# Sharing the low-part split of the query-latent norm between GpSimd and VectorE, with GpSimd's `w_v_up` weight split moved ahead of it

A Trainium2 kernel in raw Bass, reviewed for correctness before it was run.

## The reference

~~~python
import jax, jax.numpy as jnp
from jax import lax
import numpy as np
D_MODEL = 1024
BATCH = 1
SEQ = 1024
DEPTH = 1
DEC_BATCH = 8
DEC_SEQ = 4
PAST_LEN = 4096
PAGE_SIZE = 128
N_HEADS = 8
QK_NOPE = 64
QK_ROPE = 32
V_DIM = 64
Q_LORA = 384
KV_LORA = 256
CONV_DIM = 512
CONV_WIDTH = 31
D_FF = 2816
N_MEM = 256
MEM_HEADS = 4
MEM_HEAD_DIM = D_MODEL // MEM_HEADS
ROPE_BASE = 10000.0
EPS = 1e-6
QUERY_BLOCK = 128
NEG_INF = -1e30
ATTN_SCALE = (QK_NOPE + QK_ROPE) ** -0.5
MEM_SCALE = MEM_HEAD_DIM ** -0.5
D_IN = Q_LORA + KV_LORA + QK_ROPE + 2 * CONV_DIM
D_MIX = N_HEADS * V_DIM + CONV_DIM
kernel_name = 'hymba_mla_conformer_macaron_decoder_step'
def rmsnorm(x, g):
    xf = x.astype(jnp.float32)
    y = xf * lax.rsqrt(jnp.mean(xf * xf, axis=-1, keepdims=True) + EPS)
    return (y * g.astype(jnp.float32)).astype(x.dtype)
def layernorm(x, g, b):
    xf = x.astype(jnp.float32)
    mu = jnp.mean(xf, axis=-1, keepdims=True)
    var = jnp.mean(jnp.square(xf - mu), axis=-1, keepdims=True)
    y = (xf - mu) * lax.rsqrt(var + EPS) * g.astype(jnp.float32) + b.astype(jnp.float32)
    return y.astype(x.dtype)
def rope(x, pos):
    half = QK_ROPE // 2
    inv = ROPE_BASE ** (-jnp.arange(half, dtype=jnp.float32) / half)
    ang = pos.astype(jnp.float32)[:, None] * inv[None, :]
    shp = (pos.shape[0],) + (1,) * (x.ndim - 3) + (half,)
    cos = jnp.cos(ang).reshape(shp)
    sin = jnp.sin(ang).reshape(shp)
    xf = x.astype(jnp.float32)
    x1, x2 = xf[..., :half], xf[..., half:]
    return jnp.concatenate([x1 * cos - x2 * sin, x2 * cos + x1 * sin], axis=-1).astype(x.dtype)
def swiglu_ffn(x, g, w_gate, w_up, w_down):
    h = rmsnorm(x, g)
    return (jax.nn.silu(h @ w_gate) * (h @ w_up)) @ w_down
def mixer_project(x, pos, mix_norm, w_in, q_norm, w_q_up, kv_norm, w_k_up):
    B, T = x.shape[:2]
    z = rmsnorm(x, mix_norm) @ w_in
    cq, ckv, kr, uc = jnp.split(z, [Q_LORA, Q_LORA + KV_LORA, Q_LORA + KV_LORA + QK_ROPE], axis=-1)
    q = (rmsnorm(cq, q_norm) @ w_q_up).reshape(B, T, N_HEADS, QK_NOPE + QK_ROPE)
    q_nope, q_rope = q[..., :QK_NOPE], rope(q[..., QK_NOPE:], pos)
    q_lat = jnp.einsum('bthd,chd->bthc', q_nope, w_k_up)
    c_kv = rmsnorm(ckv, kv_norm)
    k_rope = rope(kr, pos)
    a, gt = jnp.split(uc, 2, axis=-1)
    u = a * jax.nn.sigmoid(gt)
    return q_lat, q_rope, c_kv, k_rope, u
def mla_attend(q_lat, q_rope, q_pos, segs):
    B, Q = q_lat.shape[:2]
    blk = QUERY_BLOCK if Q % QUERY_BLOCK == 0 else Q
    nb = Q // blk
    def to_blocks(a):
        return jnp.moveaxis(a.reshape((B, nb, blk) + a.shape[2:]), 1, 0)
    def one_block(args):
        ql, qr, qp = args
        scores = []
        for c, kr, kp in segs:
            s = (jnp.einsum('bqhc,btc->bhqt', ql, c)
                 + jnp.einsum('bqhr,btr->bhqt', qr, kr)).astype(jnp.float32) * ATTN_SCALE
            scores.append(jnp.where(kp[None, :] <= qp[:, None], s, NEG_INF))
        p = jax.nn.softmax(jnp.concatenate(scores, axis=-1), axis=-1).astype(ql.dtype)
        out = None
        off = 0
        for c, _, kp in segs:
            n = kp.shape[0]
            part = jnp.einsum('bhqt,btc->bqhc', p[..., off:off + n], c)
            out = part if out is None else out + part
            off += n
        return out
    o = lax.map(one_block, (to_blocks(q_lat), to_blocks(q_rope), q_pos.reshape(nb, blk)))
    return jnp.moveaxis(o, 0, 1).reshape(B, Q, N_HEADS, KV_LORA)
def conv_module(u_ext, conv_w, conv_b, ln_g, ln_b):
    y = lax.conv_general_dilated(u_ext, conv_w[:, None, :].astype(u_ext.dtype), window_strides=(1,),
                                 padding='VALID', dimension_numbers=('NWC', 'WIO', 'NWC'),
                                 feature_group_count=CONV_DIM) + conv_b
    return jax.nn.silu(layernorm(y, ln_g, ln_b))
def mix_output(o_lat, u_ext, w_v_up, conv_w, conv_b, ln_g, ln_b, w_out):
    B, T = o_lat.shape[:2]
    mla_o = jnp.einsum('bqhc,chv->bqhv', o_lat, w_v_up).reshape(B, T, N_HEADS * V_DIM)
    conv_o = conv_module(u_ext, conv_w, conv_b, ln_g, ln_b)
    return jnp.concatenate([mla_o, conv_o], axis=-1) @ w_out
def memory_kv(mem, mem_norm, w_mk, w_mv):
    B = mem.shape[0]
    mn = rmsnorm(mem, mem_norm)
    mk = (mn @ w_mk).reshape(B, N_MEM, MEM_HEADS, MEM_HEAD_DIM)
    mv = (mn @ w_mv).reshape(B, N_MEM, MEM_HEADS, MEM_HEAD_DIM)
    return mk, mv
def cross_attend(x, cross_norm, w_cq, mk, mv, w_co):
    B, T = x.shape[:2]
    q = (rmsnorm(x, cross_norm) @ w_cq).reshape(B, T, MEM_HEADS, MEM_HEAD_DIM)
    s = jnp.einsum('bthd,bmhd->bhtm', q, mk.astype(q.dtype)).astype(jnp.float32) * MEM_SCALE
    p = jax.nn.softmax(s, axis=-1).astype(q.dtype)
    o = jnp.einsum('bhtm,bmhd->bthd', p, mv.astype(q.dtype)).reshape(B, T, D_MODEL)
    return o @ w_co
def setup_inputs(seed: int = 0) -> dict:
    key = jax.random.key(seed)
    keys = iter(jax.random.split(key, 48))
    f32 = jnp.float32
    def nrm(shape, scale=1.0):
        return jax.random.normal(next(keys), shape, f32) * scale
    def gain(n):
        return 1.0 + nrm((DEPTH, n), 0.01)
    n_pages = PAST_LEN // PAGE_SIZE
    n_used = DEC_BATCH * n_pages
    n_phys = (n_used * 5) // 4
    perm = jax.random.permutation(next(keys), n_phys)
    page_table = perm[:n_used].reshape(DEC_BATCH, n_pages).astype(jnp.int32)
    inp = {}
    inp['x_prompt'] = nrm((BATCH, SEQ, D_MODEL))
    inp['x_sample'] = nrm((DEC_BATCH, DEC_SEQ, D_MODEL))
    inp['mem_prompt'] = nrm((BATCH, N_MEM, D_MODEL))
    inp['cache_kv_latent'] = nrm((DEPTH, n_phys, PAGE_SIZE, KV_LORA))
    inp['cache_k_rope'] = nrm((DEPTH, n_phys, PAGE_SIZE, QK_ROPE))
    inp['state_conv'] = nrm((DEPTH, DEC_BATCH, CONV_WIDTH - 1, CONV_DIM), 0.5)
    inp['cache_mem_k'] = nrm((DEPTH, DEC_BATCH, N_MEM, MEM_HEADS, MEM_HEAD_DIM))
    inp['cache_mem_v'] = nrm((DEPTH, DEC_BATCH, N_MEM, MEM_HEADS, MEM_HEAD_DIM))
    inp['page_table'] = page_table
    inp['ffn1_norm'] = gain(D_MODEL)
    inp['ffn1_w_gate'] = nrm((DEPTH, D_MODEL, D_FF), D_MODEL ** -0.5)
    inp['ffn1_w_up'] = nrm((DEPTH, D_MODEL, D_FF), D_MODEL ** -0.5)
    inp['ffn1_w_down'] = nrm((DEPTH, D_FF, D_MODEL), D_FF ** -0.5)
    inp['mix_norm'] = gain(D_MODEL)
    inp['w_in'] = nrm((DEPTH, D_MODEL, D_IN), D_MODEL ** -0.5)
    inp['q_norm'] = gain(Q_LORA)
    inp['w_q_up'] = nrm((DEPTH, Q_LORA, N_HEADS * (QK_NOPE + QK_ROPE)), Q_LORA ** -0.5)
    inp['kv_norm'] = gain(KV_LORA)
    inp['w_k_up'] = nrm((DEPTH, KV_LORA, N_HEADS, QK_NOPE), KV_LORA ** -0.5)
    inp['w_v_up'] = nrm((DEPTH, KV_LORA, N_HEADS, V_DIM), KV_LORA ** -0.5)
    inp['conv_w'] = nrm((DEPTH, CONV_WIDTH, CONV_DIM), CONV_WIDTH ** -0.5)
    inp['conv_b'] = nrm((DEPTH, CONV_DIM), 0.01)
    inp['conv_ln_g'] = gain(CONV_DIM)
    inp['conv_ln_b'] = nrm((DEPTH, CONV_DIM), 0.01)
    inp['w_out'] = nrm((DEPTH, D_MIX, D_MODEL), D_MIX ** -0.5)
    inp['cross_norm'] = gain(D_MODEL)
    inp['mem_norm'] = gain(D_MODEL)
    inp['w_cq'] = nrm((DEPTH, D_MODEL, D_MODEL), D_MODEL ** -0.5)
    inp['w_mk'] = nrm((DEPTH, D_MODEL, D_MODEL), D_MODEL ** -0.5)
    inp['w_mv'] = nrm((DEPTH, D_MODEL, D_MODEL), D_MODEL ** -0.5)
    inp['w_co'] = nrm((DEPTH, D_MODEL, D_MODEL), D_MODEL ** -0.5)
    inp['ffn2_norm'] = gain(D_MODEL)
    inp['ffn2_w_gate'] = nrm((DEPTH, D_MODEL, D_FF), D_MODEL ** -0.5)
    inp['ffn2_w_up'] = nrm((DEPTH, D_MODEL, D_FF), D_MODEL ** -0.5)
    inp['ffn2_w_down'] = nrm((DEPTH, D_FF, D_MODEL), D_FF ** -0.5)
    inp['final_norm'] = 1.0 + nrm((D_MODEL,), 0.01)
    return inp
def reference(x_prompt, x_sample, mem_prompt, cache_kv_latent, cache_k_rope, state_conv,
              cache_mem_k, cache_mem_v, page_table,
              ffn1_norm, ffn1_w_gate, ffn1_w_up, ffn1_w_down,
              mix_norm, w_in, q_norm, w_q_up, kv_norm, w_k_up, w_v_up,
              conv_w, conv_b, conv_ln_g, conv_ln_b, w_out,
              cross_norm, mem_norm, w_cq, w_mk, w_mv, w_co,
              ffn2_norm, ffn2_w_gate, ffn2_w_up, ffn2_w_down, final_norm):
    xp, xs = x_prompt, x_sample
    T = xp.shape[1]
    Bd, Td = xs.shape[:2]
    pos_p = jnp.arange(T, dtype=jnp.int32)
    pos_s = PAST_LEN + jnp.arange(Td, dtype=jnp.int32)
    pos_past = jnp.arange(PAST_LEN, dtype=jnp.int32)
    kvl_p, kr_p, cs_p, mk_p, mv_p = [], [], [], [], []
    kvl_s, kr_s, cs_s = [], [], []
    for l in range(DEPTH):
        xp = xp + 0.5 * swiglu_ffn(xp, ffn1_norm[l], ffn1_w_gate[l], ffn1_w_up[l], ffn1_w_down[l])
        xs = xs + 0.5 * swiglu_ffn(xs, ffn1_norm[l], ffn1_w_gate[l], ffn1_w_up[l], ffn1_w_down[l])
        q_lat, q_rope, c_kv, k_rope, u = mixer_project(
            xp, pos_p, mix_norm[l], w_in[l], q_norm[l], w_q_up[l], kv_norm[l], w_k_up[l])
        o_lat = mla_attend(q_lat, q_rope, pos_p, ((c_kv, k_rope, pos_p),))
        u_ext = jnp.pad(u, ((0, 0), (CONV_WIDTH - 1, 0), (0, 0)))
        xp = xp + mix_output(o_lat, u_ext, w_v_up[l], conv_w[l], conv_b[l],
                             conv_ln_g[l], conv_ln_b[l], w_out[l])
        kvl_p.append(c_kv)
        kr_p.append(k_rope)
        cs_p.append(u_ext[:, -(CONV_WIDTH - 1):])
        q_lat, q_rope, c_new, kr_new, u = mixer_project(
            xs, pos_s, mix_norm[l], w_in[l], q_norm[l], w_q_up[l], kv_norm[l], w_k_up[l])
        past_c = cache_kv_latent[l][page_table].reshape(Bd, PAST_LEN, KV_LORA).astype(c_new.dtype)
        past_kr = cache_k_rope[l][page_table].reshape(Bd, PAST_LEN, QK_ROPE).astype(kr_new.dtype)
        o_lat = mla_attend(q_lat, q_rope, pos_s,
                           ((past_c, past_kr, pos_past), (c_new, kr_new, pos_s)))
        u_ext = jnp.concatenate([state_conv[l].astype(u.dtype), u], axis=1)
        xs = xs + mix_output(o_lat, u_ext, w_v_up[l], conv_w[l], conv_b[l],
                             conv_ln_g[l], conv_ln_b[l], w_out[l])
        kvl_s.append(c_new)
        kr_s.append(kr_new)
        cs_s.append(u_ext[:, -(CONV_WIDTH - 1):])
        mk, mv = memory_kv(mem_prompt, mem_norm[l], w_mk[l], w_mv[l])
        xp = xp + cross_attend(xp, cross_norm[l], w_cq[l], mk, mv, w_co[l])
        xs = xs + cross_attend(xs, cross_norm[l], w_cq[l], cache_mem_k[l], cache_mem_v[l], w_co[l])
        mk_p.append(mk)
        mv_p.append(mv)
        xp = xp + 0.5 * swiglu_ffn(xp, ffn2_norm[l], ffn2_w_gate[l], ffn2_w_up[l], ffn2_w_down[l])
        xs = xs + 0.5 * swiglu_ffn(xs, ffn2_norm[l], ffn2_w_gate[l], ffn2_w_up[l], ffn2_w_down[l])
    y_prompt = rmsnorm(xp, final_norm)
    y_sample = rmsnorm(xs, final_norm)
    return (y_prompt, y_sample,
            jnp.stack(kvl_p), jnp.stack(kr_p), jnp.stack(cs_p), jnp.stack(mk_p), jnp.stack(mv_p),
            jnp.stack(kvl_s), jnp.stack(kr_s), jnp.stack(cs_s))
_drawn_inputs = setup_inputs
def setup_inputs(seed=0):
    import zlib
    import numpy as np
    out = dict(_drawn_inputs(seed))
    spreads = {}
    factors = {'cache_kv_latent': 3.28,
     'cache_k_rope': 6.067,
     'ffn1_norm': 8.0,
     'mix_norm': 5.098,
     'q_norm': 8.0,
     'kv_norm': 16.64,
     'conv_b': 26.522,
     'conv_ln_g': 64.0,
     'conv_ln_b': 64.0,
     'cross_norm': 26.112,
     'mem_norm': 17.115,
     'ffn2_norm': 46.841,
     'final_norm': 34.561}
    for name, (base, spread) in spreads.items():
        noise = np.random.default_rng([zlib.crc32(name.encode()), seed]).standard_normal(out[name].shape)
        drawn = base * np.exp(spread * noise) if base else spread * noise
        out[name] = __import__('jax').numpy.asarray(drawn.astype(out[name].dtype))
    for name, factor in factors.items():
        out[name] = (out[name] * factor).astype(out[name].dtype)
    return out
~~~

## The kernel before

This version passed the check below.

Parts that the change does not touch are left out, as marked.

~~~python
from contextlib import ExitStack
import numpy as np
import concourse.bass as bass
from concourse import mybir
F32 = mybir.dt.float32
F32R = mybir.dt.float32r
I32 = mybir.dt.int32
ALU = mybir.AluOpType
ACT = mybir.ActivationFunctionType
AX_X = mybir.AxisListType.X
P = 128
D_MODEL = 1024
SEQ = 1024
DEC_BATCH = 8
DEC_SEQ = 4
PAST_LEN = 4096
PAGE = 128
N_HEADS = 8
QK_NOPE = 64
QK_ROPE = 32
QK = QK_NOPE + QK_ROPE
V_DIM = 64
Q_LORA = 384
KV_LORA = 256
CONV_DIM = 512
CONV_WIDTH = 31
D_FF = 2816
N_MEM = 256
MEM_HEADS = 4
MEM_HEAD_DIM = D_MODEL // MEM_HEADS
ROPE_BASE = 10000.0
EPS = 1e-6
NEG_INF = -1e30
ATTN_SCALE = QK ** -0.5
MEM_SCALE = MEM_HEAD_DIM ** -0.5
NS = DEC_BATCH * DEC_SEQ
T = SEQ + NS
NTT = 3
TT = T // NTT
KC = D_MODEL // P
QT = SEQ // P
PAST = CONV_WIDTH - 1
FF_CHUNKS = D_FF // P
FF_GROUPS = (6, 5)
FF_ROUNDS = FF_CHUNKS // sum(FF_GROUPS)
N_PAGES = PAST_LEN // PAGE
ROW_KEYS = 16
ROWS = PAGE // ROW_KEYS
HALF_PAGES = P // ROWS
HALVES = N_PAGES // HALF_PAGES
UNITS = DEC_BATCH * HALVES
SLOTS = 5
US = PAST + SEQ + DEC_BATCH * (PAST + DEC_SEQ)
U_S0 = PAST + SEQ
U_FFN = 2 * FF_CHUNKS + KC * FF_ROUNDS * len(FF_GROUPS)
U_WIN = U_FFN
U_KV = U_WIN + 14
U_OUT = U_KV + 2
U_CQ = U_OUT + KC
U_CO = U_CQ + KC
U_FFN2 = U_CO + KC
U_ALL = U_FFN2 + U_FFN
G_FFN1, G_MIX, G_CROSS, G_MEM, G_FFN2, G_FINAL = (8 * i for i in range(6))
G_Q = 48
G_KV = 51
G_CONVB = 53
G_LNG = 57
G_LNB = 61
N_G = 65
C_IDENT = 0
C_ONES = 128
C_CMASK = 256
C_ROT = 384
C_SEL = C_ROT + P
C_SMASK = C_SEL + P
C_RMASK = C_SMASK + DEC_BATCH * NS
C_FOLD = C_RMASK + DEC_BATCH
C_ROW = C_FOLD + P
C_COS = -(-(C_ROW + 1) // 8) * 8
C_SIN = C_COS + T
N_C = C_SIN + T
# ... lines 82 to 123 left out
def hybrid_layer(nc, a, o):
    ctx = ExitStack()
    with ctx:
# ... lines 127 to 168 left out
        GMAX = max(FF_GROUPS)
# ... lines 170 to 193 left out
        XS = x_off + 4 * 9 * (KV_LORA + QK_ROPE) + 8704 + 4 * T
# ... lines 195 to 223 left out
        SLOT = 4 * ROW_KEYS * KV_LORA
# ... lines 225 to 273 left out
        RING = 7
# ... lines 275 to 277 left out
        ps = ctx.enter_context(nc.psum_tensor("ps", [P, 8, 512], F32))
        sems = {}
        def sem(name):
            if name not in sems:
                sems[name] = ctx.enter_context(nc.semaphore(name))
# ... lines 283 to 290 left out
        def wait_apart(eng, s, value):
            eng.wait_ge(s, value)
            eng.nop(nofuse=True)
        def product(pe, out, slot, c0, m, hi, lo, start, stop, first_of_unit=False):
            mm = pe.matmul(out, w_hi[:, slot, c0:c0 + m], hi, start=start, stop=False)
            if first_of_unit:
# ... lines 297 to 308 left out
        CS_DMAS = 2 + DEC_BATCH
        (u_sig, u_mul, st_dve, krot_mm, kr_done, kvt_pe, kvt_act, cs_act, ns_done,
         k_mm, k_act, v_mm, v_dve) = (
            sem(n) for n in ("u_sig", "u_mul", "st_dve", "krot_mm_and_st_pe", "kr_done", "kvt_pe_krs_mm_and_cst_pe", "kvt_act",
                             "cst_act", "ns_done", "k_mm", "k_act", "v_mm", "v_dve"))
        st_pe, krs_mm, cs_mmx = (krot_mm, NTT), (kvt_pe, QT + 1), (kvt_pe, QT + 2)
# ... lines 315 to 318 left out
        x_keep = nc.dram_tensor("x_keep", (P, KC * T), F32, kind="Internal").ap()
        (wkt_pe, wkt_act, ql_mm, ql_done, turned_pe, turned_act, sc_mm, mx_done, mx_mm, nmr_done, nmb_done,
         dexp_done, dpt_mm, dpt_act, dpt_dve, dsums, pv_done, ob_done, ot_mm, ol_done, cvs) = (
            sem(n) for n in ("wkt_pe", "wkt_act", "ql_mm", "ql_done", "keys_turned", "keys_taken",
                             "scores_mm", "maxima", "maxima_turned_and_spread", "row_maxima", "biases", "dexp_done",
                             "dp_turned", "dp_taken_act", "dp_taken_dve", "dsums_and_recips", "dpv_done",
                             "o_scaled", "o_folded", "ol_done", "conv_steps"))
        (vup_done, mixh_pe, mixh_act, mixh_dve, lm_mm, lmu, lsub, lsq, lv_mm, lrt, lsc, lsilu, lhi, ln_lo) = (
            sem(n) for n in ("vup_done", "vup_mm_and_mixh_pe", "mixh_act", "mixh_dve", "ln_mean_mm", "ln_mu", "ln_sub",
# ... lines 328 to 335 left out
        X_HALVES = 2 * QT
# ... lines 337 to 343 left out
        SETS = [(t, range(h0, h0 + n)) for t in range(QT) for n in [4 if t < 2 else 2 if t < 4 else 1]
                for h0 in range(0, N_HEADS, n)]
        SET_HEADS = [sum(len(hs) for _, hs in SETS[:i]) for i in range(len(SETS) + 1)]
        SET_TURNS = [-(-(t + 1) * len(hs) // 4) for t, hs in SETS]
        TURNS_BEFORE = [sum(SET_TURNS[:i]) for i in range(len(SETS) + 1)]
        AT_TOTAL = 2 * QT
        QG = [(True, r, tt) for r in range(2) for tt in range(NTT)] + [(False, i, tt) for i in range(4) for tt in range(NTT)]
        Q_EV = [sum(1 if rope else 2 for rope, _, _ in QG[:i]) for i in range(len(QG) + 1)]
        ROPE_DMAS = 2 * N_HEADS
# ... lines 353 to 380 left out
        CONV_TOTAL = 4 * (CONV_WIDTH + 1)
        TURNS = 9
        TURN_OF = [(0, 0), (0, 1), (0, 2), (0, 3), None, (1, 0), (1, 1), (1, 2), (1, 3)]
# ... lines 384 to 391 left out
        X_STEPS = 2 * QT
        ring_in = [(mem_w_in[0], 16 * KC), (mem_w_in[1], 16 * KC), (pages_in, 16 * HALF_PAGES), (gains_in_d, 16 * 12),
                   (ropes_in, 16 * ROPE_DMAS), (x_landed[0], 16 * 3), (x_landed[1], 16 * 2)]
        def x_stat(kind, j):
            return small[:, 16 + 8 * kind + 2 * (j % 4):18 + 8 * kind + 2 * (j % 4)]
        def ring_ready(g):
            return ring_in[g % RING][0], ring_in[g % RING][1] + 16 * (g // RING + 1)
        def ring_used(g):
            b, c = g // 4, g % 4
            return (ckt_pe, 4 * b + 2 * c + 2) if c < 2 else (cpv_done, 2 * b + c - 1)
        xo_hi, xo_lo = ([x[:, 0:4, SEQ:T].rearrange("p (h c) n -> p c h n", c=2) for x in pair]
                        for pair in ((h_hi, hx_hi), (h_lo, hx_lo)))
        norm_ends = [0, 0, 0]
        class Norm:
            s_sq, s_ms, s_rt, s_rs, s_xn, s_hi, s_lo = (
                sem("norm_" + s) for s in ("squares", "sums", "roots", "recips", "scaled", "hi", "lo"))
            def __init__(self, n, width, g0, tiles, nt, src, hi, lo, by_plane, second):
                self.second = second
                self.n, self.width, self.g0, self.tiles, self.nt = n, width, g0, tiles, nt
                self.src, self.hi, self.lo = src, hi, lo
                self.of, self.ot, self.oh = norm_ends
                norm_ends[0] += n * len(tiles)
                norm_ends[1] += len(tiles)
                norm_ends[2] += n * len(tiles)
                self.split_order = ([(tt, k) for k in range(n) for tt in range(NTT)] if by_plane else
                                    [(tt, k) for tt in range(NTT) for k in range(n)])
            def scaled_all(self):
                return self.s_xn, self.of + self.n * len(self.tiles)
            def split_planes(self, k):
                return self.s_lo, self.oh + max(i for i, (_, kk) in enumerate(self.split_order) if kk <= k) + 1
            def split_all(self):
                return self.s_lo, self.oh + len(self.split_order)
            def squares(self, act, tt):
                c0, w = self.tiles[tt]
                for k in range(self.n):
                    i = self.of + tt * self.n + k
                    sq = tt * self.n + k
                    if sq >= 3 or self.second:
                        act.wait_ge(self.s_ms, max(i - 2, self.of))
                    act.activation(self.nt["sq"][:, sq % 3, 0:w], self.src(k, c0, w), ACT.Square).then_inc(self.s_sq, 1)
            def root(self, act, tt):
                act.wait_ge(self.s_ms, self.of + (tt + 1) * self.n)
                if tt >= 2 or self.second:
                    act.wait_ge(self.s_rs, self.ot + max(tt - 1, 0))
                w = self.tiles[tt][1]
                act.activation(self.nt["rt"][:, tt % 2, 0:w], ps[:, 6 + tt % 2, 0:w], ACT.Sqrt,
                               bias=epsc[:, 0:1], scale=1.0 / self.width).then_inc(self.s_rt, 1)
            def highs(self, act):
                for tt, k in self.split_order:
                    c0, w = self.tiles[tt]
                    act.wait_ge(self.s_xn, self.of + tt * self.n + k + 1)
                    act.activation(self.hi(k, c0, w), self.src(k, c0, w), ACT.Copy).then_inc(self.s_hi, 1)
            def sum(self, pe, tt):
                w = self.tiles[tt][1]
                if tt >= 2:
                    pe.wait_ge(self.s_rt, self.ot + tt - 1)
                for k in range(self.n):
                    i = tt * self.n + k
                    pe.wait_ge(self.s_sq, self.of + i + 1)
                    pe.matmul(ps[:, 6 + tt % 2, 0:w], ones, self.nt["sq"][:, i % 3, 0:w],
                              start=(k == 0), stop=(k == self.n - 1)).then_inc(self.s_ms, 1)
            def lows(self, pool):
                for i, (tt, k) in enumerate(self.split_order):
                    c0, w = self.tiles[tt]
                    pool.wait_ge(self.s_hi, self.oh + i + 1)
                    pool.tensor_tensor(self.lo(k, c0, w), self.src(k, c0, w), self.hi(k, c0, w).bitcast(F32),
                                       ALU.subtract).then_inc(self.s_lo, 1)
            def scale(self, dve):
                for tt, (c0, w) in enumerate(self.tiles):
                    if tt >= 2 or self.second:
                        dve.wait_ge(self.s_xn, self.of + max(tt - 1, 0) * self.n)
                    dve.wait_ge(self.s_rt, self.ot + tt + 1)
                    dve.reciprocal(self.nt["rs"][:, tt % 2, 0:w], self.nt["rt"][:, tt % 2, 0:w]).then_inc(self.s_rs, 1)
                    dve.wait_ge(self.s_rs, self.ot + tt + 1)
                    for k in range(self.n):
                        y = self.src(k, c0, w)
                        dve.scalar_tensor_tensor(out=y, in0=y, scalar=gains[:, self.g0 + k:self.g0 + k + 1],
                                                 in1=self.nt["rs"][:, tt % 2, 0:w], op0=ALU.mult, op1=ALU.mult).then_inc(self.s_xn, 1)
        TILES = [(t * TT, TT) for t in range(NTT)]
        class LateNorm:
            s_sq, s_ms, s_rt, s_rs, s_acc, s_hi, s_lo = (Norm.s_sq, Norm.s_ms, Norm.s_rt, Norm.s_rs, Norm.s_xn,
                                                         Norm.s_hi, Norm.s_lo)
            def __init__(self, g0, nt, hi, lo, early=True, split=True):
                self.g0, self.nt, self.rs, self.hi, self.lo, self.early = g0, nt, nt["rs"], hi, lo, early
                self.of, self.ot = norm_ends[:2]
                norm_ends[0] += KC * NTT
                norm_ends[1] += NTT
                if split:
                    self.splits_follow()
            def splits_follow(self):
                self.oh = norm_ends[2]
                norm_ends[2] += KC * NTT
            def split_done(self, tt, k=KC - 1):
                return self.s_lo, self.oh + (NTT * k + tt + 1 if self.early else KC * tt + k + 1)
            def planes(self, pe, tt, k):
                if k == 0:
# ... lines 488 to 490 left out
            def product(self, pe, out, s, k, tt):
                self.planes(pe, tt, k)
                return product(pe, out, s, k * P, P, self.hi(k, tt * TT, TT), self.lo(k, tt * TT, TT), k == 0, k == KC - 1,
                               tt == 0 and k == 0)
            def factors(self, tt):
# ... lines 496 to 527 left out
            def high(self, act, tt, k):
                act.activation(self.hi(k, tt * TT, TT), x_res[:, k, tt * TT:(tt + 1) * TT], ACT.Copy,
                               scale=gains[:, self.g0 + k:self.g0 + k + 1]).then_inc(self.s_hi, 1)
            def low(self, dve, tt, k):
                dve.wait_ge(self.s_hi, self.oh + (NTT * k + tt + 1 if self.early else KC * tt + k + 1))
                dve.scalar_tensor_tensor(
                    out=self.lo(k, tt * TT, TT), in0=x_res[:, k, tt * TT:(tt + 1) * TT],
                    scalar=gains[:, self.g0 + k:self.g0 + k + 1], in1=self.hi(k, tt * TT, TT).bitcast(F32),
                    op0=ALU.mult, op1=ALU.subtract).then_inc(self.s_lo, 1)
            def roots(self, act):
                for tt in range(NTT):
# ... lines 539 to 585 left out
        FF_SIZES = [(sum(FF_GROUPS[:i]), n) for i, n in enumerate(FF_GROUPS)]
        FF_SPAN = sum(FF_GROUPS)
        DN_ROUND = len(FF_GROUPS) * KC
        U_ROUND = 2 * FF_SPAN + DN_ROUND
        class FFN:
            gate_done, up_done, down_done, gate_scaled, silu_done, mul_done, ghi_done, g_ready, x_ready = (
                sem("ffn_" + s) for s in ("gate", "up", "down", "gate_scaled", "silu", "mul", "ghi", "glo", "xres"))
            CHUNKS = NTT * FF_CHUNKS
            DOWNS = NTT * DN_ROUND * FF_ROUNDS
            def __init__(self, nth, u0, norm, nxt, wg, wu, wd):
                self.u0, self.wg, self.wu, self.wd = u0, wg, wu, wd
                self.oc, self.od, self.nth = nth * self.CHUNKS, nth * self.DOWNS, nth
                self.norm, self.nxt = norm, nxt
            def done(self):
                return self.x_ready, 2 * NTT + self.od + self.DOWNS
            def first_load(self, sp, s):
                w = (self.wg, self.wu)[s].rearrange("(k p) f -> p k f", p=P)
                sp.dma_start(w_raw[:, s, :].rearrange("p (k f) -> p k f", k=KC), w[:, :, 0:P]).then_inc(w_landed[s], 16)
            def loads(self, sp, first):
                def unit(n, slot, dst, src, free):
                    if not free:
                        sp.wait_ge(w_split, n - 1)
                    sp.dma_start(dst, src).then_inc(w_landed[slot], 16)
                wgr = self.wg.rearrange("(k p) f -> p k f", p=P)
                wur = self.wu.rearrange("(k p) f -> p k f", p=P)
# ... lines 611 to 625 left out
            def pe(self, pe, opening=None):
                for r in range(FF_ROUNDS):
                    for gi, (c0, n) in enumerate(FF_SIZES):
                        u_g = self.u0 + r * U_ROUND + 2 * c0 + gi * KC
                        def chunk_products(c, sums=False):
                            chunk = r * FF_SPAN + c0 + c
                            for s, done in enumerate((self.gate_done, self.up_done)):
# ... lines 633 to 635 left out
                                for tt in range(NTT):
                                    pe.wait_ge(self.x_ready, downs + s * (tt + 1))
                                    pe.wait_ge((self.gate_scaled, self.mul_done)[s], self.oc + NTT * chunk + tt + 1)
                                    for k in range(KC):
                                        mm = self.norm.product(pe, ps[:, NTT * s + tt, 0:TT], s, k, tt)
                                    mm.then_inc(done, 1)
                                if sums:
                                    self.norm.sums_after(pe, s)
# ... lines 644 to 699 left out
            def free_at_first(self, dve):
                dve.nop().then_inc(self.gate_scaled, NTT)
                dve.nop().then_inc(self.mul_done, NTT)
                dve.nop().then_inc(self.x_ready, 2 * NTT)
            def dve(self, dve):
                rs = self.norm.rs
                for r in range(FF_ROUNDS):
                    for gi, (c0, n) in enumerate(FF_SIZES):
                        def gated_chunk(c, recips=False):
# ... lines 709 to 717 left out
                            def g_low(tt):
                                dve.wait_ge(self.ghi_done, self.oc + NTT * chunk + tt + 1)
                                dve.tensor_tensor(g_lo[:, bass.ds(c, 1), tt * TT:(tt + 1) * TT], gated[:, tt:tt + 1, :],
                                                  g_hi[:, bass.ds(c, 1), tt * TT:(tt + 1) * TT].bitcast(F32),
                                                  ALU.subtract).then_inc(self.g_ready, 1)
                            for tt in range(NTT):
                                dve.wait_ge(self.up_done, self.oc + NTT * chunk + tt + 1)
# ... lines 725 to 768 left out
        class OutProjection:
            mm_done, taken = sem("linear_mm"), sem("linear_taken")
            BLOCKS = 2 * KC
            def __init__(self, nth, name, u0, nxt, hi, lo):
                self.nxt, self.u0, self.o, self.hi, self.lo = nxt, u0, nth * NTT * self.BLOCKS, hi, lo
                self.w = a[name][0].rearrange("(k p) f -> p k f", p=P)
# ... lines 775 to 787 left out
            def first_block(self, pe, mb, ready):
                pe.wait_ge(w_split, self.u0 + mb // 2 + 1)
                for tt in range(NTT):
                    for done, value in ready(tt):
                        pe.wait_ge(done, value)
                    self.block(pe, 0, mb, mb // 2 % 2, mb % 2, tt)
            def second_blocks(self, pe, ready):
                with pe.Fori(0, 2) as m:
                    for s in range(2):
                        pe.wait_ge(w_split, self.u0 + 4 + 2 * m + s + 1)
                        for q in range(2):
                            for tt in range(NTT):
                                for done, value in ready(tt):
                                    pe.wait_ge(done, value)
                                self.block(pe, 1, 4 * m + 2 * s + q, s, q, tt)
            def first_add(self, dve, mb):
# ... lines 804 to 845 left out
        TOK = [(t * P, P) for t in range(QT)] + [(SEQ, NS)]
        LAST_TOK = [((tt + 1) * TT - 1) // P for tt in range(NTT)]
        X_TURNS = [0, 1, 2, 3, 4, 5, 8, 6, 7]
        X_BANKS = {0: (6, 7), 1: (2, 5), 2: (1, 4), 3: (6, 7), 4: (2, 5), 5: (1, 4), 8: (6, 7), 6: (2, 5), 7: (6, 7)}
        X_AFTER = {3: 0, 4: 1, 5: 2, 8: 3, 6: 4, 7: 8}
        X_OF_WINDOW = [(0, 1, 2), (3, 4, 5), (8, 6, 7)]
        X_LOADS = [((0,), x_parts[0]), ((1,), x_parts[1]), ((2,), x_parts[2]), ((3, 4), x_parts[3]), ((5, 6), x_parts[4]), ((8,), x_landed[1]),
# ... lines 853 to 857 left out
        def _(sp):
            sp.dma_start(ident, a["const"][:, C_IDENT:C_IDENT + P]).then_inc(const_in, 16)
            for n, (tiles, landed) in enumerate(X_LOADS):
# ... lines 861 to 863 left out
                else:
                    sp.dma_start(x_in[:, i:i + len(tiles), :],
                                 a["x_prompt"][0, i * P:(i + len(tiles)) * P, :].rearrange("(t p) d -> p t d", p=P)).then_inc(landed, 16)
                if n < 2:
                    ffn1.first_load(sp, n)
# ... lines 869 to 878 left out
            for m, cols in enumerate([0, P, 2 * P, 3 * P, 4 * P, KR0]):
                sp.wait_ge(w_split, U_WIN + m - 1)
                sp.dma_start(dst[m % 2], wr[:, :, cols:cols + P]).then_inc(w_landed[m % 2], 16)
                if m == 1:
                    sp.wait_ge(*ffn1.done())
                    sp.dma_start(x_keep, x_res[:, :, :].rearrange("p k t -> p (k t)")).then_inc(x_moved, 16)
            with sp.Fori(0, 4) as j:
# ... lines 886 to 890 left out
            for s, name in enumerate(("w_k_up", "w_v_up")):
                sp.wait_ge(w_split, U_KV + s - 1)
                sp.dma_start(w_raw[:, s, :].rearrange("p (k f) -> p k f", k=2),
                             a[name][0].rearrange("(k p) h d -> p k (h d)", p=P)).then_inc(w_landed[s], 16)
            for k in range(3):
                if k < 2:
                    sp.wait_ge(w_split, U_KV + k + 1)
                else:
                    sp.wait_ge(wq_split, 4)
                sp.dma_start(w_raw[:, k % 2, 0:N_HEADS * QK], a["w_q_up"][0, k * P:(k + 1) * P, :]).then_inc(wq_landed[k % 2], 16)
            sp.wait_ge(z_mm, 14 * NTT)
            sp.wait_ge(kr_done, NTT)
            sp.wait_ge(*q_n.split_planes(0))
            for h in range(N_HEADS):
                sp.dma_start(k_all[QK_NOPE:QK, h, :], kr_f[QK_NOPE:QK, 0:SEQ]).then_inc(ropes_in, 16)
# ... lines 906 to 947 left out
            def ring_load(g):
                b, c = g // 4, g % 4
                src = a["cache_mem_k" if c < 2 else "cache_mem_v"][0, b].rearrange("(t p) h d -> t p (h d)", p=P)[c % 2]
                sp.dma_start(ring[g % RING][:, :], src).then_inc(ring_in[g % RING][0], 16)
            sp.wait_ge(w_split, U_CO)
            for g in range(5):
# ... lines 954 to 978 left out
        def _(pool):
            pool.memset(epsc[:, :], EPS).then_inc(eps_in, 1)
            def split(m, s, first=False, w=1024):
                n = 2 * m + s
                pool.wait_ge(w_landed[s], 16 * (m + 1))
                if not first:
                    wait_apart(pool, w_used, n)
                pool.tensor_copy(w_hi[:, s, 0:w], w_raw[:, s, 0:w]).then_inc(w_hi_done, 1)
                low_part(m, s, w)
            def low_part(m, s, w=1024):
                pool.wait_ge(w_hi_done, 2 * m + s + 1)
                pool.tensor_tensor(w_lo[:, s, 0:w], w_raw[:, s, 0:w], w_hi[:, s, 0:w].bitcast(F32),
                                   ALU.subtract).then_inc(w_split, 1)
            split(0, 0, True)
            split(0, 1, True)
            with pool.Fori(1, U_KV // 2) as m:
                split(m, 0)
                split(m, 1)
            pool.wait_ge(kvt_pe, QT + 1)
            pool.wait_ge(ns_done, 1)
            kv_n.lows(pool)
            split(U_KV // 2, 0)
            q_n.lows(pool)
            split(U_KV // 2, 1)
            pool.wait_ge(u_mul, 20)
            for k in range(3):
                raw = w_raw[:, k % 2, 0:N_HEADS * QK]
                pool.wait_ge(wq_landed[k % 2], WQ_LANDED[k % 2] + 16 * (k // 2 + 1))
                raw = raw.rearrange("p (h c) -> p h c", c=QK)
                parts = [(raw[:, :, c0:c1], *(x[:, k, N_HEADS * c0:N_HEADS * c1].rearrange("p (h c) -> p h c", h=N_HEADS)
                                             for x in (wq_hi, wq_lo))) for c0, c1 in ((0, QK_NOPE), (QK_NOPE, QK))]
                for src, hi, _ in parts:
                    pool.tensor_copy(hi, src).then_inc(wq_split, 1)
                for n, (src, hi, lo) in enumerate(parts):
                    pool.wait_ge(wq_split, 4 * k + n + 1)
                    pool.tensor_tensor(lo, src, hi.bitcast(F32), ALU.subtract).then_inc(wq_split, 1)
            pool.wait_ge(rows_done, 1)
            for h in range(UNITS):
                if h == 0:
                    pool.wait_ge(qp_mm, len(QG))
                elif h == 1:
                    pool.wait_ge(at_o, AT_TOTAL)
                elif h == SLOTS - 1:
                    pool.wait_ge(ql_mm, 2)
                elif h >= SLOTS:
# ... lines 1024 to 1031 left out
            with pool.Fori(U_OUT // 2, U_CO // 2) as m:
                split(m, 0)
                split(m, 1)
            pool.wait_ge(csc_mm, DEC_BATCH)
            pool.wait_ge(*ring_used(27))
            with pool.Fori(U_CO // 2, U_ALL // 2) as m:
                split(m, 0)
                split(m, 1)
        @block.tensor
        def _(pe):
            def x_turned(i):
                c0, w = TOK[i]
                pe.wait_ge(*next((landed, 16) for tiles, landed in X_LOADS if i in tiles))
                if i in X_AFTER:
                    pe.wait_ge(*x_taken(X_AFTER[i]))
# ... lines 1047 to 1099 left out
            def kv_turned(i):
                c0, w = TOK[i]
                if i == 0:
                    pe.wait_ge(q_n.s_rt, q_n.ot + NTT)
                    pe.wait_ge(*kv_n.scaled_all())
                if i >= 2:
# ... lines 1106 to 1118 left out
            def between(n):
# ... lines 1120 to 1130 left out
                elif n == 7:
                    pe.wait_ge(kv_n.s_rt, kv_n.ot + NTT)
                    q_n.sum(pe, 0)
                    q_n.sum(pe, 1)
                elif n == 8:
                    q_n.sum(pe, 2)
                elif 12 <= n <= 12 + QT:
                    kv_turned(n - 12)
# ... lines 1139 to 1158 left out
            pe.wait_ge(*kv_n.split_all())
            pe.wait_ge(w_split, U_KV + 1)
            for i in range(N_HEADS):
                if i >= 4:
# ... lines 1163 to 1168 left out
            pe.wait_ge(u_mul, 20)
            pe.wait_ge(st_dve, 8)
            for k in range(4):
                mm = pe.transpose(ps[0:PAST, 6, k * P:(k + 1) * P], uy[:, 1 + k, SEQ:SEQ + PAST], ident)
            mm.then_inc(cs_mmx[0], 1)
            pe.wait_ge(un_done, 4)
            for k in range(4):
                mm = pe.transpose(ps[0:NS, 7, k * P:(k + 1) * P], u_new[:, k, :], ident)
            mm.then_inc(cs_mmx[0], 1)
            pe.wait_ge(w_split, U_KV + 2)
            for t in range(QT):
                if t >= 2:
                    pe.wait_ge(v_dve, t - 1)
                for k in range(2):
                    hi, lo = (x[:, k, t * P:(t + 1) * P] for x in (ckv_hi, ckv_lo))
                    w = [x[:, 1, k * 512:(k + 1) * 512] for x in (w_hi, w_lo)]
                    mm = pe.matmul(ps[:, 4 + t % 2, :], hi, w[0], start=(k == 0), stop=False)
                    if t == 0 and k == 0:
                        mm.then_inc(w_used, 1)
                    pe.matmul(ps[:, 4 + t % 2, :], lo, w[0], start=False, stop=False)
                    mm = pe.matmul(ps[:, 4 + t % 2, :], hi, w[1], start=False, stop=(k == 1))
                mm.then_inc(v_mm, 1)
            pe.wait_ge(*q_n.split_all())
            pe.wait_ge(k_act, 2 * N_HEADS)
            pe.wait_ge(v_dve, QT)
            pe.wait_ge(cs_act, 2)
            pe.wait_ge(wq_split, 12)
            def q_group(i):
                rope, n, tt = QG[i]
                if i >= 6:
                    pe.wait_ge(q_ev, Q_EV[i - 5])
                for k in range(3):
                    hi, lo = cq_hi[:, k, tt * TT:(tt + 1) * TT], cq_low(k, tt * TT, TT)
                    c0 = N_HEADS * QK_NOPE + n * P if rope else n * P
                    w = [x[:, k, c0:c0 + P] for x in (wq_hi, wq_lo)]
                    out = ps[:, i % 6, 0:TT]
                    pe.matmul(out, w[0], hi, start=(k == 0), stop=False)
                    pe.matmul(out, w[0], lo, start=False, stop=False)
                    mm = pe.matmul(out, w[1], hi, start=False, stop=(k == 2))
                mm.then_inc(qp_mm, 1)
            def q_rotated(i):
                r, tt = QG[i][1:]
                if i >= 2:
                    pe.wait_ge(rp_a, i - 1)
                pe.wait_ge(q_ev, Q_EV[i + 1])
# ... lines 1214 to 1605 left out
        def _(act):
# ... lines 1607 to 1622 left out
            mix_n.roots(act)
            act.nop().then_inc(u_sig, NTT)
            def sigmoids(j):
                for tt in range(NTT):
# ... lines 1627 to 1663 left out
            for i in range(N_HEADS):
                if i == N_HEADS - 2:
                    act.wait_ge(*q_n.split_planes(0))
                act.wait_ge(k_mm, i + 1)
                for n in range(2):
# ... lines 1669 to 1681 left out
            for i, (rope, n, tt) in enumerate(QG):
# ... lines 1683 to 1687 left out
                if n == 0 and tt == 0:
                    act.wait_ge(kv_stored, 16 * 4)
                    act.wait_ge(cs_stored, 16 * CS_DMAS)
                    act.wait_ge(st_dve, 8)
                    act.wait_ge(ropes_in, 16 * N_HEADS)
                for g in range(2):
# ... lines 1694 to 1901 left out
        def _(dve):
# ... lines 1903 to 1924 left out
            ffn1.dve(dve)
            dve.nop().then_inc(z_dve, 2 * NTT)
            dve.nop().then_inc(u_mul, 4)
            dve.nop().then_inc(gate_rs, NTT)
            rs = mix_n.rs
            steps.mark(dve.memset(uy[:, 1:5, 0:PAST], 0.0))
# ... lines 1931 to 1981 left out
            conv_gates(1)
            q_n.scale(dve)
            conv_values(2)
            conv_gates(2)
# ... lines 1986 to 1993 left out
            for half in range(2):
                dve.wait_ge(st_pe[0], st_pe[1] + half + 1)
                for k in range(4):
                    old = uy[:, 1 + k, U_S0:US].rearrange("p (b w) -> p b w", b=DEC_BATCH)[:, 4 * half:4 * half + 4, 0:PAST]
                    dve.tensor_copy(old, ps[:, 6 + half, k * 120:(k + 1) * 120].rearrange("p (b w) -> p b w", b=4))\
                       .then_inc(st_dve, 1)
            dve.wait_ge(u_mul, 20)
            for k in range(4):
                new = uy[:, 1 + k, U_S0:US].rearrange("p (b w) -> p b w", b=DEC_BATCH)[:, :, PAST:]
                dve.tensor_copy(u_new[:, k, :].rearrange("p (b w) -> p b w", b=DEC_BATCH), new).then_inc(un_done, 1)
            dve.wait_ge(st_dve, 8)
            dve.wait_ge(un_done, 4)
            dve.wait_ge(z_mm, 14 * NTT)
# ... lines 2007 to 2011 left out
            CONV_OPS = CONV_WIDTH + 1
            conv_at = [0]
            def conv_steps(n):
                for step in range(conv_at[0], min(conv_at[0] + n, CONV_TOTAL)):
                    j, w = step // CONV_OPS, min(step % CONV_OPS, CONV_WIDTH - 1)
                    n_out = SEQ if w == CONV_WIDTH - 1 else US - PAST
                    x, y = uy[:, j + 1, w:w + n_out], uy[:, j, 0:n_out]
                    if step:
                        dve.wait_ge(cvs, step)
                    if w == 0:
                        dve.tensor_scalar(y, x, conv_w[:, j, 0:1], gains[:, G_CONVB + j:G_CONVB + j + 1],
                                          ALU.mult, ALU.add).then_inc(cvs, 1)
                        continue
                    into = y
                    if step % CONV_OPS == CONV_WIDTH:
                        x, y = (uy[:, plane, U_S0:US].rearrange("p (b w) -> p b w", b=DEC_BATCH)[:, :, w0:w0 + DEC_SEQ]
                                for plane, w0 in ((j + 1, w), (j, 0)))
                        into = uy[:, j, SEQ:T].rearrange("p (b w) -> p b w", b=DEC_BATCH)
                    dve.scalar_tensor_tensor(out=into, in0=x, scalar=conv_w[:, j, w:w + 1], in1=y, op0=ALU.mult,
                                             op1=ALU.add).then_inc(cvs, 1)
                conv_at[0] = min(conv_at[0] + n, CONV_TOTAL)
            conv_steps(5)
            dve.wait_ge(*q_n.split_all())
            for t in range(QT):
                dve.wait_ge(v_mm, t + 1)
                dve.tensor_copy(v_all[:, t, :, 0:V_DIM], ps[:, 4 + t % 2, :].rearrange("p (h d) -> p h d", h=N_HEADS))\
                   .then_inc(v_dve, 1)
                if t % 2:
                    conv_steps(1)
            for i in range(2 * NTT):
                r, tt = QG[i][1:]
                cols = slice(tt * TT, (tt + 1) * TT)
                dve.wait_ge(rot_mm, i + 1)
                if i >= 2:
                    dve.wait_ge(rope_done, i - 1)
                dve.tensor_tensor(qr_rot[:, i % 2, :], ps[:, 6 + i % 2, 0:TT], sin4[:, cols], ALU.mult).then_inc(rp_a, 1)
                x = qr_raw[:, r, cols]
                steps.mark(dve.tensor_tensor(x, x, cos4[:, cols], ALU.mult))
                steps.wait()
                dve.wait_ge(rp_a, i + 1)
                dve.tensor_tensor(x, x, qr_rot[:, i % 2, :], ALU.add).then_inc(rope_done, 1)
            conv_steps(7)
            def maxima(i):
                t, hs = SETS[i]
# ... lines 2056 to 2071 left out
            for i in range(len(SETS) + 1):
                if i + 1 < len(SETS):
                    maxima(i + 1)
                    conv_steps(1)
                if i and half_of(i - 1)[2]:
                    dve.wait_ge(pv_mm, i)
# ... lines 2078 to 2083 left out
            steps.wait()
            dve.nop().then_inc(ql_done, 1)
            def d_maxima(h):
                b, d = h // 2, h % 2
# ... lines 2088 to 2187 left out
            def ln_centred(tt):
                c0, w = TILES[tt]
                dve.wait_ge(lmu, tt + 1)
                for k in range(4):
                    x = uy[:, k, c0:c0 + w]
                    dve.tensor_tensor(x, x, ln_mu[:, tt, 0:w], ALU.subtract).then_inc(lsub, 1)
            def ln_scaled(tt):
                c0, w = TILES[tt]
# ... lines 2196 to 2201 left out
            def ln_low(tt):
                c0, w = TILES[tt]
                for k in range(4):
                    dve.wait_ge(lhi, 4 * tt + k + 1)
                    dve.tensor_tensor(h_lo[:, 4 + k, c0:c0 + w], uy[:, k, c0:c0 + w], h_hi[:, 4 + k, c0:c0 + w].bitcast(F32),
                                      ALU.subtract).then_inc(ln_lo, 1)
            def heads_low(i):
                c0, w = TOK[i]
                dve.wait_ge(mixh_act, i + 1)
                dve.tensor_tensor(h_lo[:, 0:4, c0:c0 + w], ps[:, 1 + i % 2, :].rearrange("p (k n) -> p k n", k=4)[:, :, 0:w],
                                  h_hi[:, 0:4, c0:c0 + w].bitcast(F32), ALU.subtract).then_inc(mixh_dve, 1)
            dve.nop().then_inc(w_out.taken, 2 * NTT)
            ln_centred(0)
            for i in range(4):
# ... lines 2216 to 2233 left out
            w_out.second_adds(dve)
            dve.nop().then_inc(xq_dve, 2 * NTT)
            def query_taken(n, tt):
                dve.wait_ge(xq_mm, NTT * n + tt + 1)
# ... lines 2238 to 2255 left out
            def x_low(j):
                t = j // 2
                dve.wait_ge(xo_act, j + 1)
                dve.tensor_tensor((h_lo, hx_lo)[j % 2][:, 0:4, t * P:(t + 1) * P], ps[:, 3, :].rearrange("p (k n) -> p k n", k=4),
                                  (h_hi, hx_hi)[j % 2][:, 0:4, t * P:(t + 1) * P].bitcast(F32), ALU.subtract).then_inc(xo_dve, 1)
            def c_turned(b, c):
                dve.wait_ge(ckt_pe, 4 * b + 2 * c + 2)
# ... lines 2263 to 2300 left out
            for c in range(2):
                dve.wait_ge(coh_act, 2 * c + 2)
                for half in range(2):
                    dve.tensor_tensor(xo_lo[half][:, c], ps[:, 6 + c, half * 2 * NS:(half + 1) * 2 * NS].rearrange("p (h n) -> p h n", h=2),
                                      xo_hi[half][:, c].bitcast(F32), ALU.subtract).then_inc(coh_dve, 1)
            for mb in range(KC):
                w_co.first_add(dve, mb)
# ... lines 2308 to 2315 left out
_INS = ["x_prompt", "x_sample", "mem_prompt", "cache_kv_latent", "cache_k_rope", "state_conv", "cache_mem_k",
# ... lines 2317 to 2320 left out
_OUTS = [(1, SEQ, D_MODEL), (DEC_BATCH, DEC_SEQ, D_MODEL), (1, 1, SEQ, KV_LORA), (1, 1, SEQ, QK_ROPE),
         (1, 1, PAST, CONV_DIM), (1, 1, N_MEM, MEM_HEADS, MEM_HEAD_DIM), (1, 1, N_MEM, MEM_HEADS, MEM_HEAD_DIM),
         (1, DEC_BATCH, DEC_SEQ, KV_LORA), (1, DEC_BATCH, DEC_SEQ, QK_ROPE), (1, DEC_BATCH, PAST, CONV_DIM)]
def kernel(**inputs):
# ... lines 2325 to 2328 left out
    for name in _INS:
        x = np.ascontiguousarray(inputs[name])
        arrays[f"in_{name}"] = x
        a[name] = nc.dram_tensor(f"in_{name}", x.shape, mybir.dt.from_np(x.dtype), kind="ExternalInput").ap()
    arrays["in_const"] = constant_table()
    a["const"] = nc.dram_tensor("in_const", (P, N_C), F32, kind="ExternalInput").ap()
    outs = [nc.dram_tensor(f"out_{i}", s, F32, kind="ExternalOutput").ap() for i, s in enumerate(_OUTS)]
# ... lines 2336 to 2339 left out
~~~

## The change

GpSimd carries the low halves of the q-latent split as well as the weight splits, and it delays the value and query projections. The change gives the last of the three q planes (three 352-column tiles) to VectorE, between conv steps, and signals those on `st_dve`. GpSimd splits the `w_v_up` weights before its six remaining lows. A GpSimd nop adds the missing three counts to `Norm.s_lo`, so the offsets of later norms stay as they were.

~~~diff
--- before.py
+++ after.py
@@ -411,17 +411,18 @@
                 self.src, self.hi, self.lo = src, hi, lo
                 self.of, self.ot, self.oh = norm_ends
                 norm_ends[0] += n * len(tiles)
                 norm_ends[1] += len(tiles)
+                self.lows_here = n * len(tiles) - (len(tiles) if second else 0)
                 norm_ends[2] += n * len(tiles)
                 self.split_order = ([(tt, k) for k in range(n) for tt in range(NTT)] if by_plane else
                                     [(tt, k) for tt in range(NTT) for k in range(n)])
             def scaled_all(self):
                 return self.s_xn, self.of + self.n * len(self.tiles)
             def split_planes(self, k):
                 return self.s_lo, self.oh + max(i for i, (_, kk) in enumerate(self.split_order) if kk <= k) + 1
             def split_all(self):
-                return self.s_lo, self.oh + len(self.split_order)
+                return self.s_lo, self.oh + self.lows_here
             def squares(self, act, tt):
                 c0, w = self.tiles[tt]
                 for k in range(self.n):
                     i = self.of + tt * self.n + k
@@ -450,13 +451,19 @@
                     pe.wait_ge(self.s_sq, self.of + i + 1)
                     pe.matmul(ps[:, 6 + tt % 2, 0:w], ones, self.nt["sq"][:, i % 3, 0:w],
                               start=(k == 0), stop=(k == self.n - 1)).then_inc(self.s_ms, 1)
             def lows(self, pool):
-                for i, (tt, k) in enumerate(self.split_order):
+                for i, (tt, k) in enumerate(self.split_order[:self.lows_here]):
                     c0, w = self.tiles[tt]
                     pool.wait_ge(self.s_hi, self.oh + i + 1)
                     pool.tensor_tensor(self.lo(k, c0, w), self.src(k, c0, w), self.hi(k, c0, w).bitcast(F32),
                                        ALU.subtract).then_inc(self.s_lo, 1)
+            def last_lows(self, dve, done):
+                for i, (tt, k) in list(enumerate(self.split_order))[self.lows_here:]:
+                    c0, w = self.tiles[tt]
+                    dve.wait_ge(self.s_hi, self.oh + i + 1)
+                    dve.tensor_tensor(self.lo(k, c0, w), self.src(k, c0, w), self.hi(k, c0, w).bitcast(F32),
+                                      ALU.subtract).then_inc(done, 1)
             def scale(self, dve):
                 for tt, (c0, w) in enumerate(self.tiles):
                     if tt >= 2 or self.second:
                         dve.wait_ge(self.s_xn, self.of + max(tt - 1, 0) * self.n)
@@ -997,10 +1004,11 @@
             pool.wait_ge(kvt_pe, QT + 1)
             pool.wait_ge(ns_done, 1)
             kv_n.lows(pool)
             split(U_KV // 2, 0)
+            split(U_KV // 2, 1)
             q_n.lows(pool)
-            split(U_KV // 2, 1)
+            pool.nop().then_inc(Norm.s_lo, NTT)
             pool.wait_ge(u_mul, 20)
             for k in range(3):
                 raw = w_raw[:, k % 2, 0:N_HEADS * QK]
                 pool.wait_ge(wq_landed[k % 2], WQ_LANDED[k % 2] + 16 * (k // 2 + 1))
@@ -1188,8 +1196,9 @@
                     pe.matmul(ps[:, 4 + t % 2, :], lo, w[0], start=False, stop=False)
                     mm = pe.matmul(ps[:, 4 + t % 2, :], hi, w[1], start=False, stop=(k == 1))
                 mm.then_inc(v_mm, 1)
             pe.wait_ge(*q_n.split_all())
+            pe.wait_ge(st_dve, 8 + NTT)
             pe.wait_ge(k_act, 2 * N_HEADS)
             pe.wait_ge(v_dve, QT)
             pe.wait_ge(cs_act, 2)
             pe.wait_ge(wq_split, 12)
@@ -2029,9 +2038,11 @@
                         into = uy[:, j, SEQ:T].rearrange("p (b w) -> p b w", b=DEC_BATCH)
                     dve.scalar_tensor_tensor(out=into, in0=x, scalar=conv_w[:, j, w:w + 1], in1=y, op0=ALU.mult,
                                              op1=ALU.add).then_inc(cvs, 1)
                 conv_at[0] = min(conv_at[0] + n, CONV_TOTAL)
-            conv_steps(5)
+            conv_steps(2)
+            q_n.last_lows(dve, st_dve)
+            conv_steps(3)
             dve.wait_ge(*q_n.split_all())
             for t in range(QT):
                 dve.wait_ge(v_mm, t + 1)
                 dve.tensor_copy(v_all[:, t, :, 0:V_DIM], ps[:, 4 + t % 2, :].rearrange("p (h d) -> p h d", h=N_HEADS))\
~~~

## The check

The check is the build for the chip, then a run in the instruction-level simulator with its race detector on. The run must end, and the outputs must be finite and agree with the reference within bounds. The ways it can end:

A. it passes
B. a data race: two accesses to the same memory (SBUF, PSUM or DRAM) that nothing orders, a PSUM bank conflict among them
C. a semaphore race: a wait that different increments can meet, or an increment or clear that is not ordered with a wait and can change what the wait sees
D. deadlock or hang: instructions wait on each other for ever, whether the build finds the cycle, the simulator stops, or the run times out
E. NaN or inf turns up in an output or on the way
F. wrong values: finite, but they differ from the reference by more than the check allows
G. a read of memory that was never written or still holds another tile's data, or an access out of bounds
H. the build refuses the kernel: no space, an operand or instruction that the hardware rules do not allow, or a check of the builder such as low-precision accumulation
I. the chip stops the program with an error

## The review, before the run

**Counts.** For `q_n`, n=3 and there are 3 tiles. The use of `split_planes(0)` suggests that it is by-plane, and the sums order suggests that it is the `second` norm. Then `lows_here` = 9−3 = 6: planes 0 and 1 on GpSimd, plane 2 on VectorE. `kv_n` keeps all 6. Let O be `q_n.oh`. GpSimd adds 6 and the nop adds 3, ending at O+9, which is what `norm_ends[2]` reserves. The totals agree.

**`st_dve`.** It takes 8 increments from the state copies, then 3 from `last_lows`. All three old waits ask for 8. `dve.wait_ge(st_dve, 8)` precedes the new increments on the same engine. PE waits for `8 + NTT` = 11 before the q groups. Safe.

**Deadlock.** U_KV=90, so `split(U_KV // 2, 1)` is unit 91. It waits for `w_used` ≥ 91, the first K product. That product needs `kv_n.split_all()` and `w_split` ≥ 91, and GpSimd supplies both earlier. ACT needs q plane 0 only at head 6, after the first K product. VectorE's wait on `s_hi` was already implied by its old wait for nine lows a few conv steps later. No cycle found.

**VectorE hazards.** `last_lows` reads planes that `scale` wrote on VectorE. The chain `s_xn` → ACT high → `s_hi` orders that read. `v_all` may lie over the q source. Steps 3 and 4 of `conv_steps(3)` wait on `cvs` increments issued after `last_lows`, so with in-order completion the lows are done before `v_all` is written. dtype and shapes match the GpSimd form.

**Destination of plane 2.** `cq_low(2, …)` is not shown. On GpSimd its write followed `kvt_pe` ≥ 9 and `ns_done`. On VectorE earlier waits have to stand in for these. This is a moderate risk of an unordered overwrite.

**Least trusted: `pool.nop().then_inc(Norm.s_lo, NTT)`.** It directly follows six tensor_tensors that increment the same semaphore, with no wait on their completion. The Trainium skill (PSUM, "Engine vs sequencer instructions") says that a nop runs on the sequencer, which waits only for earlier instructions to be dispatched. Its increment can fire while they are in flight.

With j lows complete and the nop fired, the value is O+j+3:
- `split_planes(0)` waits for O+3 on ACT (heads 6 and 7) and on SP (`k_all` rope rows). It can pass with j=0 on ACT.
- `split_all()` waits for O+6 on PE and VectorE. It can pass with j=3, before any of plane 1.

The six lows fit in GpSimd's queue of 8. Their `s_hi` waits are likely met already, because `split(…, 1)` now stands in front of them. So the nop can run well ahead of the completions.

PE is rescued by `wq_split` ≥ 12, which comes from later GpSimd work. ACT and VectorE have no such second wait. ACT apparently reuses the q source for `k_all`, so an early pass would overwrite a plane that GpSimd is still reading.

The visible old nops that increment do so before other counts on their semaphore, as in `free_at_first`. The one on `ql_done` also comes after `steps.wait()`. This nop is the first visible one that trails unfinished increments of its own semaphore while others wait on intermediate values. A detector that separates issue from completion sees two sets of increments that can meet one wait. The code already waits for same-engine reuse (`rope_done`, `s_xn`), which suggests that it does. If it instead treats a nop as completing in engine order, the version passes.

A wait for `s_lo` ≥ O+6 before the nop would close this, as would putting the extra 3 on the last low's own increment.

**Numerics.** The subtraction is the same on either engine, so no wrong values are expected when the order holds.

A 0.34, B 0.14, C 0.43, D 0.03, E 0.01, F 0.02, G 0.01, H 0.02, I 0.00

Forecast: C.

## The result

The version failed with a semaphore race.

~~~text
SemaphoreRace: Activation (I-11542) waits for semaphore $241 norm_lo >= 57, which can be met by Pool (I-963) (incremented it to 55), Pool (I-965) (incremented it to 56), Pool (I-967) (incremented it to 57) and also by Pool (I-974) (incremented it to 63): on hardware the wait may pass after either.
~~~

## The repair

A later version passed the same check. Against the failing version:

~~~diff
--- before.py
+++ after.py
@@ -449,20 +449,20 @@
                 for k in range(self.n):
                     i = tt * self.n + k
                     pe.wait_ge(self.s_sq, self.of + i + 1)
                     pe.matmul(ps[:, 6 + tt % 2, 0:w], ones, self.nt["sq"][:, i % 3, 0:w],
                               start=(k == 0), stop=(k == self.n - 1)).then_inc(self.s_ms, 1)
             def lows(self, pool):
                 for i, (tt, k) in enumerate(self.split_order[:self.lows_here]):
                     c0, w = self.tiles[tt]
                     pool.wait_ge(self.s_hi, self.oh + i + 1)
-                    pool.tensor_tensor(self.lo(k, c0, w), self.src(k, c0, w), self.hi(k, c0, w).bitcast(F32),
-                                       ALU.subtract).then_inc(self.s_lo, 1)
+                    pool.tensor_tensor(self.lo(k, c0, w), self.src(k, c0, w), self.hi(k, c0, w).bitcast(F32), ALU.subtract)\
+                        .then_inc(self.s_lo, 1 if i + 1 < self.lows_here else len(self.split_order) - i)
             def last_lows(self, dve, done):
                 for i, (tt, k) in list(enumerate(self.split_order))[self.lows_here:]:
                     c0, w = self.tiles[tt]
                     dve.wait_ge(self.s_hi, self.oh + i + 1)
                     dve.tensor_tensor(self.lo(k, c0, w), self.src(k, c0, w), self.hi(k, c0, w).bitcast(F32),
                                       ALU.subtract).then_inc(done, 1)
             def scale(self, dve):
                 for tt, (c0, w) in enumerate(self.tiles):
                     if tt >= 2 or self.second:
@@ -1001,19 +1001,18 @@
             with pool.Fori(1, U_KV // 2) as m:
                 split(m, 0)
                 split(m, 1)
             pool.wait_ge(kvt_pe, QT + 1)
             pool.wait_ge(ns_done, 1)
             kv_n.lows(pool)
             split(U_KV // 2, 0)
             split(U_KV // 2, 1)
             q_n.lows(pool)
-            pool.nop().then_inc(Norm.s_lo, NTT)
             pool.wait_ge(u_mul, 20)
             for k in range(3):
                 raw = w_raw[:, k % 2, 0:N_HEADS * QK]
                 pool.wait_ge(wq_landed[k % 2], WQ_LANDED[k % 2] + 16 * (k // 2 + 1))
                 raw = raw.rearrange("p (h c) -> p h c", c=QK)
                 parts = [(raw[:, :, c0:c1], *(x[:, k, N_HEADS * c0:N_HEADS * c1].rearrange("p (h c) -> p h c", h=N_HEADS)
                                              for x in (wq_hi, wq_lo))) for c0, c1 in ((0, QK_NOPE), (QK_NOPE, QK))]
                 for src, hi, _ in parts:
                     pool.tensor_copy(hi, src).then_inc(wq_split, 1)
~~~

## Which parts matter

Each of these was run through the same check:

- only the part of the repair at lines 458 to 459 (from `pool.tensor_tensor(self.lo(k, c0, w), self.src(k, c0, w), self.hi(k, c`) of the failing version: failed with a semaphore race, as before
- only the part of the repair at lines 1010 to 1010 (from `pool.nop().then_inc(Norm.s_lo, NTT)`) of the failing version: deadlocked ("DeadlockException: Deadlock detected! / simulate(): machine quiescent with 14 timeline(s) still parked — deadlock: /   core 0 I-1135: parked on SemWait { wait: SyncWait { sync_type: semaphore, id: 104, ant_name: Some("w_used"), wait_mode: sem_ge_reg, wait_value: None, wait_reg: Some("Pool_tmp_1132") }, receive_overhead_ns: 8 }")

## Why

**The fault.** `q_n.lows(pool)` now runs six of the nine lows. `last_lows` signals the other three on `st_dve`. To keep the count of `Norm.s_lo` whole for later norms, the change adds `pool.nop().then_inc(Norm.s_lo, NTT)` right after the six lows. Nothing makes that nop wait until the lows have finished.

**The numbers.** The tool's values fix the offset: `norm_lo` stands at 54 when `q_n` starts. This fits two late norms of 24 and six `kv_n` lows, though the constructor calls are left out.
- The six lows take the count to 55, 56, 57, 58, 59 and 60, and the nop takes it to 63. The message gives 55 to 57 to Pool I-963, I-965 and I-967, and 63 to I-974.
- I-963 to I-967 are two apart, as a wait and a `tensor_tensor` per low would give. The sixth low would then be I-973, which makes I-974 the nop.
- The waiter needs 57, which is `split_planes(0)`: 54 plus three lows of plane 0. The visible ACT line is `act.wait_ge(*q_n.split_planes(0))`, taken at `i == N_HEADS - 2`.

If the nop's increment lands before any low completes, 54 + 3 = 57 meets the wait with no low written. So two different sets of increments can meet one wait, and the tool reports that. The same arithmetic reaches `split_all()` at 60: three lows plus the nop also give 60. The tool names only the ACT wait.

**The repair.** The last low now carries `len(self.split_order) - i`. For `q_n` that is 9 − 5 = 4, so the count goes from 59 to 63 when the sixth low completes. For `kv_n` it is 6 − 5 = 1, as before. The nop is deleted. Now 57 can be met only through the third low and 60 only through the sixth, and the total stays 63. This cures the order and does not merely silence the check, because every increment is tied to a completed low.

**The parts.** Both halves are needed.
- With the new increment alone, the nop remains, the total becomes 66, and the run fails with a semaphore race as before.
- With the nop removed alone, the count ends at 60, three short of the offset that later norms use, and the run deadlocks.

**The deadlock.** The printed timeline, I-1135, waits on `w_used` with a register value named `Pool_tmp_1132`. That fits `wait_apart(pool, w_used, n)` in `split` inside a Pool `Fori`. I-1135 comes after the nop I-974, so the loop is most likely one of the two visible ones that follow `q_n.lows` in Pool's code, starting at `U_OUT // 2` or `U_CO // 2`.

The holder would be PE, whose products raise `w_used`. Its matching work also lies after the q projection. The likely chain is that PE stops at a later norm's wait on `s_lo` that stays three short, and Pool then stops behind PE. The other 13 timelines are not printed, so the chain is an inference.

**Unrelated lines.** The repair keeps the moved `split(U_KV // 2, 1)`, `last_lows`, the `8 + NTT` wait on `st_dve` and the split of `conv_steps(5)`. The repaired version passes with all of them.

**Not settled.** The evidence does not show which memory ACT would overwrite after an early pass. It also does not show whether the PE and VectorE waits on `q_n` would be reported once the ACT wait was quiet. A `pool.wait_ge(Norm.s_lo, …)` for the sixth low before the nop should also order it (not run).

## On a chip

Harm is possible. The Trainium skill's PSUM page, "Engine vs sequencer instructions", says that a nop's increment waits only for earlier instructions to be dispatched, so ACT can pass 57 while GpSimd is still making the plane 0 lows, and the tool says the same of hardware. By the same arithmetic VectorE can pass 60 with three lows done. Whether data is then spoiled depends on whether what these engines write after their waits lies over planes that the lows still use, and that placement is in lines left out.

## The review in hindsight

The forecast was right, and it named the line, the mechanism and the waiter. The deciding step was to ask what orders the nop after the six lows, and then to compute the value with j lows done: O+j+3. That gives "It can pass with j=0" for `split_planes(0)` on ACT, which is exactly 57 from 54 in the tool's message.

One of its two suggested fixes, "putting the extra 3 on the last low's own increment", is the repair that passed.

One step was looser than it sounds. "PE is rescued by `wq_split` ≥ 12" concerns data only. PE's wait for `split_all()` at 60 can still be met by two sets of increments, which is the thing this check objects to. That did not change the letter.

## What to carry to other kernels

When a change moves part of a counted job to another engine and pads the old semaphore with a nop, compute the value with the nop first and each possible number of the remaining pieces done, from none up, and compare it with every intermediate wait on that semaphore. A trailing nop with no wait or explicit drain between the work and it is not a completion signal; the repair that passed here put the padding on the last producing instruction's own increment. Check also that each engine whose wait counted the moved work now waits on its new semaphore or is ordered behind that work by another wait, since the padding does not say that this work is done. Do not simply drop the padding: with the nop removed alone, the count stayed three short and the run deadlocked.
